# A change to a kernel

A Trainium2 kernel in raw Bass. Each change is traced through the code before it is run; then its result is given, and at the end why.

## The inputs

From the reference program:

~~~python
D_MODEL = 1024
BATCH = 1
SEQ = 1024
DEPTH = 2
DEC_BATCH = 8
DEC_SEQ = 8
PAST_LEN = 1024
PAGE_SIZE = 128
N_A_LAYERS = DEPTH // 2
N_B_LAYERS = DEPTH - N_A_LAYERS
N_HEADS = 16
HEAD_DIM = D_MODEL // N_HEADS
CONV_WIDTH = 3
D_FF = -(-8 * D_MODEL // (3 * 256)) * 256
PLE_DIM = 256
Q_BLOCK = 128
EPS = 1e-6
FORGET_BIAS_INIT = 3.0
kernel_name = "yoco_shortconv_forgetting_attn_step"
_drawn_inputs = setup_inputs
def setup_inputs(seed: int = 0) -> dict:
    key = jax.random.key(seed)
    ks = jax.random.split(key, 28)
    n_pages = PAST_LEN // PAGE_SIZE
    n_used = DEC_BATCH * n_pages
    n_pool = n_used + n_used // 4
    def nrm(k, shape, scale):
        return jax.random.normal(k, shape, jnp.float32) * scale
    return {
        'x_prompt': nrm(ks[0], (BATCH, SEQ, D_MODEL), 1.0),
        'x_sample': nrm(ks[1], (DEC_BATCH, DEC_SEQ, D_MODEL), 1.0),
        'state_conv': nrm(ks[2], (N_A_LAYERS, DEC_BATCH, CONV_WIDTH - 1, D_MODEL), 1.0),
        'cache_k': nrm(ks[3], (n_pool, PAGE_SIZE, N_HEADS, HEAD_DIM), 1.0),
        'cache_v': nrm(ks[4], (n_pool, PAGE_SIZE, N_HEADS, HEAD_DIM), 1.0),
        'cache_logf': jax.nn.log_sigmoid(FORGET_BIAS_INIT + nrm(ks[5], (n_pool, PAGE_SIZE, N_HEADS), 1.0)),
        'page_table': jax.random.permutation(ks[6], n_pool)[:n_used].reshape(DEC_BATCH, n_pages).astype(jnp.int32),
        'p_prompt': nrm(ks[7], (DEPTH, BATCH, SEQ, PLE_DIM), 1.0),
        'p_sample': nrm(ks[8], (DEPTH, DEC_BATCH, DEC_SEQ, PLE_DIM), 1.0),
        'norm_g': 1.0 + nrm(ks[9], (DEPTH, 4, D_MODEL), 0.02),
        'w_in': nrm(ks[10], (N_A_LAYERS, D_MODEL, 3 * D_MODEL), D_MODEL ** -0.5),
        'w_conv': nrm(ks[11], (N_A_LAYERS, CONV_WIDTH, D_MODEL), CONV_WIDTH ** -0.5),
        'w_out': nrm(ks[12], (N_A_LAYERS, D_MODEL, D_MODEL), D_MODEL ** -0.5),
        'g_kv': 1.0 + nrm(ks[13], (D_MODEL,), 0.02),
        'w_k': nrm(ks[14], (D_MODEL, D_MODEL), D_MODEL ** -0.5),
        'w_v': nrm(ks[15], (D_MODEL, D_MODEL), D_MODEL ** -0.5),
        'w_f': nrm(ks[16], (D_MODEL, N_HEADS), D_MODEL ** -0.5),
        'b_f': FORGET_BIAS_INIT + nrm(ks[17], (N_HEADS,), 0.1),
        'w_q': nrm(ks[18], (N_B_LAYERS, D_MODEL, D_MODEL), D_MODEL ** -0.5),
        'w_o': nrm(ks[19], (N_B_LAYERS, D_MODEL, D_MODEL), D_MODEL ** -0.5),
        'w_gate': nrm(ks[20], (DEPTH, D_MODEL, D_FF), D_MODEL ** -0.5),
        'w_up': nrm(ks[21], (DEPTH, D_MODEL, D_FF), D_MODEL ** -0.5),
        'w_down': nrm(ks[22], (DEPTH, D_FF, D_MODEL), D_FF ** -0.5),
        'w_ple': nrm(ks[23], (DEPTH, PLE_DIM, D_MODEL), PLE_DIM ** -0.5),
        'w_ple_gate': nrm(ks[24], (DEPTH, D_MODEL, D_MODEL), D_MODEL ** -0.5),
    }
def setup_inputs(seed=0):
    import zlib
    import numpy as np
    out = dict(_drawn_inputs(seed))
    spreads = {}
    factors = {'g_kv': 2.74}
    for name, (base, spread) in spreads.items():
        noise = np.random.default_rng([zlib.crc32(name.encode()), seed]).standard_normal(out[name].shape)
        drawn = base * np.exp(spread * noise) if base else spread * noise
        out[name] = __import__('jax').numpy.asarray(drawn.astype(out[name].dtype))
    for name, factor in factors.items():
        out[name] = (out[name] * factor).astype(out[name].dtype)
    return out
~~~

## The kernel

This version passes the check below. Parts that the changes do not touch are left out, as marked.

~~~python
from contextlib import ExitStack
import concourse.bass as bass
from concourse import mybir
F32 = mybir.dt.float32
F32R = mybir.dt.float32r
I32 = mybir.dt.int32
ALU = mybir.AluOpType
ACT = mybir.ActivationFunctionType
AX_X = mybir.AxisListType.X
ds = bass.ds
P = 128
D = 1024
C = D // P
SEQ = 1024
NB, NQ = 8, 8
NS = NB * NQ
T = SEQ + NS
H, DH = 16, 64
D_FF = 2816
PLE = 256
PAGE, NPG, POOL = 128, 8, 80
# ... lines 22 to 26 left out
TOKB = [(128 * i, 128) for i in range(8)] + [(SEQ, NS)]
NTB = len(TOKB)
# ... lines 29 to 37 left out
RAWS = 3
HLS = 2
# ... lines 40 to 45 left out
ROW_G, ROW_KV, ROW_CONV, ROW_STATE, NVEC = 0, 8, 9, 12, 28
REG = C * T * 4
B0 = 16640
A_H, A_XH, A_XL, A_Y, A_G = (B0 + i * REG for i in range(5))
A_RAW = B0 + 5 * REG
A_WH = A_RAW + RAWS * 4096
A_STG = A_WH + HLS * 4096
A_RB = A_STG + 8192
A_MISC = A_RB + 4352
def trunk(nc, ins, outs):
# ... lines 56 to 59 left out
     v_sample, logf_sample) = outs
    kT_dram = nc.dram_tensor("kT_scratch", [D, T], F32).ap()
    fsum_dram = nc.dram_tensor("fsum_scratch", [2, H, SEQ], F32R).ap()
    def sb(name, shape, dt, off):
        return nc.alloc_sbuf_tensor_at(name, shape, dt, offset=off)
# ... lines 65 to 103 left out
    off = A_MISC
# ... lines 105 to 114 left out
    ident = misc("ident", [P, P])
# ... lines 116 to 126 left out
    causal_r = sb("causal_r", [P, P], F32R, off + 512)
    ident_r = sb("ident_r", [P, P], F32R, off + 1024)
# ... lines 129 to 131 left out
    lf = misc("lf", [P, NTB, H])
    bf = misc("bf", [H, 1])
    ptab = misc("ptab", [1, NB * NPG], I32)
    segm = misc("segm", [H, NS])
    one16 = misc("one16", [H, 1])
    fsum_new = misc("fsum_new", [H, NS])
    conv_rows = sb("conv_rows", [2 + 2 * NB, D], F32, A_STG)
    fz = sb("fz", [H, T], F32, A_G + 6 * T * 4)
    flog = sb("flog", [H, T], F32, A_G + 7 * T * 4)
    raw_first = sb("raw_first", [P, SEQ], F32, A_XL + 4352)
    raw_next = sb("raw_next", [P, SEQ], F32, A_RAW)
    aug = sb("aug", [P, SEQ], F32, A_RB)
    k_hh = [sb(f"k_hh{i}", [P, SEQ], F32R, A_XH + 16384 * i) for i in range(2)]
    k_low = [sb(f"k_low{i}", [DH + 4, SEQ], F32R, A_XH + 16384 * i + 4096) for i in range(2)]
    q_hl = [sb(f"q_hl{i}", [P, SEQ], F32R, A_XH + 16384 * i + 8192) for i in range(2)]
    q_high = [sb(f"q_high{i}", [DH + 4, SEQ], F32R, A_XH + 16384 * i + 12288) for i in range(2)]
# ... lines 148 to 160 stand in the diff
    v_page = sb("v_page", [P, NPG, D], F32, A_Y)
    sprob = sb("sprob", [P, NK + NS], F32, A_XL)
# ... lines 163 to 177 stand in the diff
    qdiag = [sb(f"qdiag{i}", [P, C, QW], F32, A_STG + 512 + 1024 * i) for i in range(2)]
    SSUM = {"n_ffn0": ssum, "n_kv": ssum_kv, "n_ffn1": ssum}
    PSQ = {"n_ffn0": psq, "n_kv": psq_kv, "n_ffn1": psq}
    with ExitStack() as ctx:
        psum = ctx.enter_context(nc.psum_tensor("psum", [P, 8, 512], F32))
        def sem(name):
            return ctx.enter_context(nc.semaphore(name))
# ... lines 185 to 194 left out
        x_landed = [sem(f"x_landed{i}") for i in range(NTB)]
        vec_tr, vec_done = sem("vec_tr"), sem("vec_done")
        tr_ready = sem("tr_ready")
        tr_act, tr_dve = sem("tr_act"), sem("tr_dve")
# ... lines 199 to 240 left out
        head_landed = [sem(f"head_landed{i}") for i in range(2)]
        head_raw_landed = [sem(f"head_raw_landed{i}") for i in range(2)]
        aug_landed = [sem(f"aug_landed{i}") for i in range(2)]
        low_split = sem("low_split")
# ... lines 245 to 253 stand in the diff
        qbd_zero, qbd_ready = sem("qbd_zero"), sem("qbd_ready")
        kpage_used = sem("kpage_used")
        st_ready, st_act, st_dve = sem("st_ready"), sem("st_act"), sem("st_dve")
        cum_ready, fb_ready = sem("cum_ready"), sem("fb_ready")
        ss_ready, ss_max, ss_exp = sem("ss_ready"), sem("ss_max"), sem("ss_exp")
        sp_step = sem("sp_step")
        spv_done, so_rows = sem("spv_done"), sem("so_rows")
        so_tr, so_taken = sem("so_tr"), sem("so_taken")
        passed = sem("passed")
# ... lines 263 to 292 stand in the diff
        V0 = SLAB0["v"]
        V_END = NT * (BLK0["v"] + 6)
        def v_unit_ready(tb, half):
# ... lines 296 to 340 left out
        def _(sp):
            def cols(w, c0, n=P, k=C):
                return w[:, ds(c0, n)].rearrange("(k p) n -> p k n", p=P)
            def load(n, src, k, width, i=None, per=0):
                slot = n % RAWS
# ... lines 346 to 351 left out
                sp.dma_start(raw[slot][:, :].rearrange("p (k n) -> p k n", k=k), src)\
                    .then_inc(raw_landed[slot], 16)
# ... lines 354 to 390 left out
            def load_raw(g):
                hh, mm = g % 2, g // 2
                sp.dma_start(head_raw(g)[0:DH, :], kT_dram[DH * g:DH * g + DH, 0:SEQ]).then_inc(head_raw_landed[hh], 16)
                sp.dma_start(head_raw(g)[DH:P, :], qo[DH * hh:DH * hh + DH, mm, 0:SEQ]).then_inc(head_raw_landed[hh], 16)
# ... lines 395 to 425 left out
            sp.wait_ge(pv_done, NPAIRS)
            for pg in range(4, NPG):
                load_k(0, pg)
            with sp.Fori(1, NB) as b:
                for pg in range(NPG):
                    sp.wait_ge(kpage_used, b * NPG + (pg + 1 - NPG))
                    load_k(b, pg)
            sp.wait_ge(kpage_used, NB * NPG)
# ... lines 434 to 442 left out
        def _(pool):
# ... lines 444 to 446 left out
            for tb, (t0, n) in enumerate(TOKB):
# ... lines 448 to 456 left out
                if tb == 0:
                    pool.memset(ident[:, :], 0.0).then_inc(consts, 1)
# ... lines 459 to 489 left out
            def store_rows(tr0, prompt, sample):
                for tb, (t0, n) in enumerate(TOKB):
                    pool.wait_ge(tr_act, tr0 + tb + 1)
                    pool.wait_ge(tr_dve, tr0 + tb + 1)
# ... lines 494 to 501 left out
            pool.dma_start(logf_sample.rearrange("b t h -> (b t) h"), lf[P - NS:P, 8, :]).then_inc(f_stored, 16)
# ... lines 503 to 511 left out
            def load_head(g):
                hh, mm = g % 2, g // 2
                keys = kT_dram[DH * g:DH * g + DH, 0:SEQ]
                queries = qo[DH * hh:DH * hh + DH, mm, 0:SEQ]
                if g > 1:
                    pool.wait_ge(s_ready, NI * (g - 1))
                else:
                    pool.wait_ge(slab_used, v_slab_used(2 * C))
                for half in range(2):
                    pool.dma_start(k_hh[hh][DH * half:DH * half + DH, :], keys).then_inc(head_landed[hh], 16)
                if g == 0:
                    pool.wait_ge(slab_used, v_slab_used(2 * C + 2))
                for half in range(2):
                    pool.dma_start(q_hl[hh][DH * half:DH * half + DH, :], queries).then_inc(head_landed[hh], 16)
                if g == 0:
                    pool.wait_ge(slab_used, v_slab_used(V_FIRST_CHUNKS - 1))
                pool.dma_start(q_high[hh][0:DH, :], queries).then_inc(head_landed[hh], 16)
# ... lines 529 to 531 left out
            def low_parts(g):
                hh = g % 2
                pool.wait_ge(head_raw_landed[hh], 32 * (g // 2 + 1))
                pool.wait_ge(head_landed[hh], 80 * (g // 2 + 1))
# ... lines 536 to 541 left out
            def store_v(tb):
                t0, n = TOKB[tb]
                pool.wait_ge(tr_act, TR_V + tb + 1)
                pool.wait_ge(tr_dve, TR_V + tb + 1)
# ... lines 546 to 548 left out
                else:
                    pool.dma_start(v_sample.rearrange("b t h d -> (b t) (h d)"), rows_out[NTB % 2][0:n, :])\
                        .then_inc(rows_stored[NTB % 2], 16)
# ... lines 552 to 564 left out
            def load_v(b):
                for pg in range(NPG):
                    pool.wait_ge(spv_done, b * (NPG + 1) + (pg + 1))
# ... lines 568 to 573 left out
            pool.memset(nexpand[:, :], 0.0).then_inc(consts, 1)
            pool.memset(qsel[:, :], 0.0).then_inc(consts, 1)
            pool.memset(wmask[:, :], 0.0).then_inc(consts, 1)
            pool.wait_ge(consts, 9)
            mask(nexpand[:, :], [[1, H], [0, NQ]], 0, -1, ALU.not_equal, -1.0)
            mask(qsel[:, :], [[0, H], [1, NQ]], 0, -1, ALU.not_equal, 1.0)
            mask(wmask[:, :], [[1, 120]], -56, 0)
            pool.wait_ge(consts, 12)
            mask(wmask[:, :], [[-1, 120]], 56, 1)
            for r in range(2):
                pool.wait_ge(rows_stored[r], 16 * 5)
            for i in range(2):
# ... lines 586 to 592 stand in the diff
                load_head(g)
                load_rows(g)
                low_parts(g)
# ... lines 596 to 603 stand in the diff
            ffn(1)
            for m in range(C - 1):
                pool.wait_ge(y_rows, NT * (m + 1))
                pool.dma_start(y_rows_of(m, 0, 8), yrow[m % 2][:, 0:8, :]).then_inc(y_stored[m % 2], 16)
                pool.dma_start(y_sample_of(m), yrow[m % 2][P - NS:P, 8, :]).then_inc(y_stored[m % 2], 16)
            pool.wait_ge(y_rows, NT * C)
            pool.dma_start(y_sample_of(C - 1), yrow[(C - 1) % 2][P - NS:P, 8, :]).then_inc(last_sample_stored, 16)
# ... lines 611 to 619 left out
        def _(act_e):
            A = nc.scalar.activation
            def hi(n, gain=None, i=None, per=0, multiplied=None):
# ... lines 623 to 632 left out
                if gain is None:
                    A(out[:, :], src[:, :], ACT.Copy).then_inc(hi_ready, 1)
# ... lines 635 to 661 left out
            def joint(name, y_, squares, post_row, pre_row, ffn_slab):
# ... lines 663 to 684 left out
                def first_taken(u, t):
                    t0, n = TILES[t]
                    act_e.wait_ge(acc_ready, ready(b0 + 8, t, True, u))
                    A((act, up_raw)[u][:, t0:t0 + n], acc(u, t), ACT.Copy).then_inc(acc_free, 1)
# ... lines 689 to 736 left out
            def keep_row(q):
                t0, n = TILES[q % NT]
                act_e.wait_ge(row_ready, q + 1)
                A(rbB[:, t0:t0 + n], psum[:, 7, 0:n], ACT.Copy).then_inc(row_kept, 1)
            def take_in(tb):
                t0, n = TOKB[tb]
                act_e.wait_ge(tr_ready, 2 * (TR_X + tb) + 1)
                A(h[:, 0:4, t0:t0 + n], psum[:, X_BANK[tb], :].rearrange("p (c t) -> p c t", c=4)[:, :, 0:n], ACT.Copy)\
                    .then_inc(tr_act, 1)
            def x_high(t):
                t0, n = TILES[t]
                act_e.wait_ge(tr_act, 3 * t + 3)
                act_e.wait_ge(tr_dve, 3 * t + 3)
# ... lines 750 to 764 left out
            def x_row_kept(t):
                t0, n = TILES[t]
                act_e.wait_ge(x_row, t + 1)
                A(rbB[:, t0:t0 + n], psum[:, 6 + t % 2, 0:n], ACT.Copy).then_inc(x_kept, 1)
            def row(tr0, tb, bank=None):
                g, r, n = tr0 + tb, ROWS0[tr0] + tb, TOKB[tb][1]
                bank = 2 * (g % 3) if bank is None else bank
# ... lines 772 to 774 left out
                A(rows_out[r % 2][0:n, 0:512], psum[0:n, bank, :], ACT.Copy).then_inc(tr_act, 1)
# ... lines 776 to 808 left out
            def ffn(layer):
# ... lines 810 to 847 left out
                def p_high(k):
                    t0, t1 = p_group(k)
                    act_e.wait_ge(p_tr, PGRPS * layer + k + 1)
                    A(pT_hi[:, :, t0:t1], psum[:, 6 + k % 2, :].rearrange("p (c t) -> p c t", c=2)[:, :, 0:t1 - t0],
                      ACT.Copy).then_inc(p_hi_ready, 1)
# ... lines 853 to 879 left out
                c0, post_row = layer * 22, ROW_G + 4 * layer + 3
# ... lines 881 to 888 left out
            def ple(layer, last_row):
                n0, b0 = SLAB0[f"pg{layer}"], BLK0[f"pg{layer}"]
                def embedded(m, t):
# ... lines 892 to 895 left out
                    A(emb_of(m, t), item_bank(g, t), ACT.Copy).then_inc(acc_free, 1)
# ... lines 897 to 932 left out
                def split_hi(t):
                    t0, n = TILES[t]
                    act_e.wait_ge(ple_added, NT * (C - 1) + t + 1)
                    A(xs_hi[:, :, t0:t0 + n], h[:, :, t0:t0 + n], ACT.Copy).then_inc(xs_hi_ready, 1)
                def chunk_rows(m, t):
# ... lines 938 to 940 left out
                    A(yrow[m % 2][:, 3 * t:3 * t + 3, :], psum[:, 6 + (NT * m + t) % 2, 0:3 * P]
                      .rearrange("p (b d) -> p b d", b=3), ACT.Copy).then_inc(y_rows, 1)
# ... lines 943 to 976 left out
            A(flog[:, :], flog[:, :], ACT.Exp, scale=-1.0).then_inc(f_act, 1)
            act_e.wait_ge(f_act, 2)
            A(flog[:, :], flog[:, :], ACT.Ln, bias=ones[0:H, :]).then_inc(f_act, 1)
# ... lines 980 to 990 left out
            A(fsum_hi[:, :], fsum[:, :], ACT.Copy).then_inc(f_act, 1)
# ... lines 992 to 994 left out
            A(v_inv[:, :], psum[:, 7, 0:NTB], ACT.Copy).then_inc(v_col_kept, 1)
            act_e.wait_ge(consts, 6)
            A(causal_r[:, :], causal[:, :], ACT.Copy).then_inc(mask_ready, 1)
            A(ident_r[:, :], ident[:, :], ACT.Copy).then_inc(mask_ready, 1)
            hi_v(7)
            hi_v(8)
            def aug_keys(hh):
                A(k_low[hh][DH:DH + 4, :], aug[DH:DH + 4, :], ACT.Copy).then_inc(aug_one, 1)
            def aug_queries(hh):
                A(q_high[hh][DH:DH + 4, :], aug[DH:DH + 4, :], ACT.Copy, scale=-1.0).then_inc(aug_one, 1)
            def value_row(tb):
# ... lines 1006 to 1013 left out
                A(dst, psum[0:n, k, :], ACT.Copy, scale=v_inv[0:n, tb:tb + 1]).then_inc(tr_act, 1)
            act_e.wait_ge(kT_stored, 16)
            act_e.wait_ge(v_col_kept, 1)
            for p in range(V_PASSES):
                for tb in range(3 * p, 3 * p + 3):
                    value_row(tb)
                for s in range(C * p + C + 1, min(C * p + 2 * C + 1, V_PASSES * C)):
# ... lines 1021 to 1023 left out
                        aug_keys(0)
                    elif s == V_FIRST_CHUNKS + 1:
                        aug_queries(0)
                    elif s == V_FIRST_CHUNKS + 3:
# ... lines 1028 to 1061 stand in the diff
            def page_half(pg, count):
                act_e.wait_ge(st_ready, count)
                A(kT[pg // 4][:, 0:4, (pg % 4) * P:(pg % 4 + 1) * P],
                  psum[:, half_bank(pg, 0), :].rearrange("p (c t) -> p c t", c=4), ACT.Copy).then_inc(st_act, 1)
            def sample_exps(b, par):
                act_e.wait_ge(ss_max, b + 1)
                A(sprob[:, 0:NK], psum[:, 2 * par:2 * par + 2, :].rearrange("p a b -> p (a b)"), ACT.Exp,
                  bias=sstat[:, 2:3], accum_out=sstat[:, 3:4]).then_inc(ss_exp, 1)
                A(sprob[:, NK:NK + NS], psum[:, 7, 0:NS], ACT.Exp,
                  bias=sstat[:, 2:3], accum_out=sstat[:, 4:5]).then_inc(ss_exp, 1)
            def sample_probT(b, count):
                act_e.wait_ge(spv_done, b * (NPG + 1) + NPG + 1)
                act_e.wait_ge(st_ready, count + 1)
                A(sprobT[:, 0:4, :], psum[:, 4, :].rearrange("p (c t) -> p c t", c=4), ACT.Copy).then_inc(st_act, 1)
                act_e.wait_ge(st_ready, count + 3)
                A(sprobT[0:NS, 8, :], psum[0:NS, 6, 0:P], ACT.Copy).then_inc(st_act, 1)
            def out_back(b):
                act_e.wait_ge(so_tr, b + 1)
                cols = ds(b * NQ + SEQ, NQ)
                for i in range(2):
                    A(qo_pairs(0, DH, i, cols), po_pairs(0, DH, i), ACT.Copy).then_inc(so_taken, 1)
            def next_in(b, count):
# ... lines 1084 to 1086 left out
                A(lf_pageT[:, 0:512], psum[0:H, 4, :], ACT.Copy).then_inc(st_act, 1)
# ... lines 1088 to 1111 left out
            for t, (t0, n) in enumerate(TILES):
# ... lines 1113 to 1115 left out
                A(xs_hi[:, :, t0:t0 + n], qo[:, :, t0:t0 + n], ACT.Copy).then_inc(xs_hi_ready, 1)
# ... lines 1117 to 1119 left out
        def _(dve):
# ... lines 1121 to 1123 left out
            def lo(n, gain=None, i=None, per=0):
                part_hi, part = w_hi[n % HLS], raw[n % RAWS]
                out = w_lo[n % RAWS]
                dve.wait_ge(hi_ready, n + 1 if i is None else i * per + (n + 1))
                if gain is None:
                    V.tensor_tensor(out[:, :], part[:, :], part_hi[:, :].bitcast(F32), ALU.subtract).then_inc(lo_ready, 1)
# ... lines 1130 to 1157 left out
            def take_in(tb):
                t0, n = TOKB[tb]
                dve.wait_ge(tr_ready, 2 * (TR_X + tb) + 2)
                V.tensor_copy(h[:, 4:8, t0:t0 + n], psum[:, X_BANK[tb] + 1, :].rearrange("p (c t) -> p c t", c=4)[:, :, 0:n])\
                    .then_inc(tr_dve, 1)
            def x_low(t):
                t0, n = TILES[t]
                dve.wait_ge(tr_dve, 3 * t + 3)
# ... lines 1166 to 1173 left out
            def row(tr0, tb, bank=None):
                g, r, n = tr0 + tb, ROWS0[tr0] + tb, TOKB[tb][1]
                bank = 2 * (g % 3) + 1 if bank is None else bank
# ... lines 1177 to 1179 left out
                V.tensor_copy(rows_out[r % 2][0:n, 512:D], psum[0:n, bank, :]).then_inc(tr_dve, 1)
# ... lines 1181 to 1387 left out
            def ffn(layer):
                name = f"ffn{layer}"
                name_n = f"n_{name}"
                n0, b0, c0 = SLAB0[name], BLK0[name], layer * 22
# ... lines 1392 to 1629 left out
            V.memset(aug[DH:DH + 4, :], 1.0).then_inc(aug_one, 1)
            lo_v(7)
            lo_v(8)
            def value_row(tb):
# ... lines 1634 to 1637 left out
                if tb < 8:
                    dst = v_keys[:, tb, 512:D]
                else:
                    dve.wait_ge(fs_stored, 32)
                    dve.wait_ge(rows_stored[1], 16 * 4)
                    dst = rows_out[1][0:n, 512:D]
                V.tensor_scalar(dst, psum[0:n, k, :], v_inv[0:n, tb:tb + 1], None, ALU.mult).then_inc(tr_dve, 1)
# ... lines 1645 to 1648 left out
                for s in range(C * p + C + 1, min(C * p + 2 * C + 1, V_PASSES * C)):
                    lo_v(s)
            dve.wait_ge(tr_act, TR_V + NTB)
# ... lines 1652 to 1690 stand in the diff
                dve.wait_ge(st_ready, count)
                dve.sem_inc(kpage_used, 1)
                V.tensor_copy(kT[pg // 4][:, 4:8, (pg % 4) * P:(pg % 4 + 1) * P],
                              psum[:, half_bank(pg, 1), :].rearrange("p (c t) -> p c t", c=4)).then_inc(st_dve, 1)
            def queries(b, par):
                cols = ds(b * NQ + SEQ, NQ)
                qd = qdiag[par][:, :, :].rearrange("p (j i) n -> p j i n", i=2)
                for i in range(2):
                    copy(qd[0:DH, :, i, 16 * i:16 * i + NQ], qo_pairs(0, DH, i, cols)).then_inc(qbd_ready, 1)
                    copy(qd[DH:P, :, i, 16 * i + NQ:16 * i + 2 * NQ], qo_pairs(DH, P, i, cols)).then_inc(qbd_ready, 1)
            def sample_max(b, par):
# ... lines 1702 to 1704 left out
                V.reduce_max(sstat[:, 1:2], psum[:, 7, 0:NS], AX_X, negate=True).then_inc(sp_step, 1)
# ... lines 1706 to 1712 left out
            def sample_out(b, count, between=None):
                dve.wait_ge(spv_done, b * (NPG + 1) + NPG + 1)
                dve.wait_ge(st_ready, count + 2)
                V.tensor_copy(sprobT[:, 4:8, :], psum[:, 5, :].rearrange("p (c t) -> p c t", c=4)).then_inc(st_dve, 1)
                if between:
                    between()
                dve.wait_ge(spv_done, b * (NPG + 1) + 2 * (NPG + 1))
                V.tensor_scalar(o_rows[:, :], psum[:, 7, 0:2 * P], sstat[:, 6:7], None, ALU.mult).then_inc(so_rows, 1)
            def out_back(b):
                dve.wait_ge(so_tr, b + 1)
                cols = ds(b * NQ + SEQ, NQ)
                for i in range(2):
                    copy(qo_pairs(DH, P, i, cols), po_pairs(DH, P, i)).then_inc(so_taken, 1)
# ... lines 1726 to 1781 left out
        def _(pe):
            M = nc.tensor.matmul
# ... lines 1784 to 1823 left out
            def transposes_in(tr0, src_of):
                for tb, (t0, n) in enumerate(TOKB):
                    g = tr0 + tb
                    if g >= 3:
                        pe.wait_ge(tr_act, g - 2)
                        pe.wait_ge(tr_dve, g - 2)
# ... lines 1830 to 1840 left out
            def x_in(tb):
# ... lines 1842 to 1846 left out
                elif tb > 3:
                    pe.wait_ge(tr_act, tb - 2)
                    pe.wait_ge(tr_dve, tb - 2)
# ... lines 1850 to 1855 left out
            def x_inverse_row(t):
                pe.wait_ge(x_ready, t + 1)
                if t == 0:
                    pe.wait_ge(tr_act, NTB)
                    pe.wait_ge(tr_dve, NTB)
# ... lines 1861 to 2033 left out
            def ffn(layer):
                name = f"ffn{layer}"
                n0, b0, c0 = SLAB0[name], BLK0[name], layer * 22
# ... lines 2037 to 2175 left out
            def key_row(tb):
# ... lines 2177 to 2184 left out
                pe.wait_ge(tr_act, g)
                pe.wait_ge(tr_dve, g)
# ... lines 2187 to 2193 left out
            def forget_rows():
                pe.wait_ge(tr_act, TR_V)
                pe.wait_ge(tr_dve, TR_V)
# ... lines 2197 to 2201 left out
            def inverse_columns():
                pe.wait_ge(f_step, 6)
                nc.tensor.transpose(psum[0:H, 6, 0:P], lf[:, 8, :], ident[:, :]).then_inc(f_tr, 1)
# ... lines 2205 to 2208 left out
            for p in range(V_PASSES):
                for c in range(C):
# ... lines 2211 to 2213 left out
                    for tb in range(3 * p, 3 * p + 3):
                        t0, n = TOKB[tb]
                        xh, xl = xs_hi[:, c, t0:t0 + n], xs_lo[:, c, t0:t0 + n]
                        for half in range(2):
# ... lines 2218 to 2221 left out
                            elif c == 0:
                                pe.wait_ge((tr_act, tr_dve)[half], TR_V + tb - 2)
                            M(psum[0:n, k, :], xh, wh[:, cols], start=c == 0, stop=False)
                            M(psum[0:n, k, :], xh, wl[:, cols], start=False, stop=False)
                            ins = M(psum[0:n, k, :], xl, wh[:, cols], start=False, stop=c == C - 1)
# ... lines 2227 to 2231 left out
                        forget_rows()
                    elif s == 4:
                        inverse_columns()
            pe.wait_ge(mask_ready, 2)
# ... lines 2236 to 2317 stand in the diff
                for half in range(2):
                    if half:
                        pe.wait_ge(st_act, na + 1)
                    elif behind_probs:
# ... lines 2322 to 2324 left out
                    for c in range(4):
                        f0 = (4 * half + c) * P
                        ins = nc.tensor.transpose(psum[:, half_bank(pg, half), c * P:(c + 1) * P], kpage[pg][:, f0:f0 + P],
                                                  ident[:, :])
# ... lines 2329 to 2347 left out
            def forget_terms(out, of, first, last):
                for j in range(4):
                    ins = M(out(j), nexpand[:, rows4(j)], of, start=first, stop=last)
                return ins
            def sample_probs(b, na, nv):
                pe.wait_ge(ss_exp, b * 2 + 4)
                for g in range(3):
# ... lines 2355 to 2357 left out
                    for c in range(4 * g, min(4 * g + 4, 9)):
                        n = P if c < 8 else NS
                        ins = nc.tensor.transpose(psum[0:n, 4 + g, (c % 4) * P:(c % 4 + 1) * P],
                                                  sprob[:, c * P:c * P + n], ident[:, :])
                    ins.then_inc(st_ready, 1)
# ... lines 2363 to 2368 stand in the diff
                        ins = M(psum[rows4(j), 7, 0:2 * P], sprobT[:, pg, rows4(j)],
                                v_page[:, pg, 2 * P * j:2 * P * (j + 1)], start=pg == 0, stop=False)
                    ins.then_inc(spv_done, 1)
                for j in range(4):
                    ins = M(psum[rows4(j), 7, 0:2 * P], sprobT[0:NS, 8, rows4(j)],
                            v_new[:, 2 * P * j:2 * P * (j + 1)], start=False, stop=True)
                ins.then_inc(spv_done, 1)
            def out_back(b):
                pe.wait_ge(so_rows, b + 1)
                for i in range(2):
                    ins = nc.tensor.transpose(psum[:, 7, 2 * P + i * P:2 * P + (i + 1) * P], o_rows[:, i * P:(i + 1) * P],
                                              ident[:, :])
# ... lines 2381 to 2443 left out
def kernel(**inputs):
# ... lines 2445 to 2449 left out
    arrays, ins, outs = {}, [], []
    for name in _INS:
        a = _np.ascontiguousarray(inputs[name])
        arrays[f"in_{name}"] = a
        ins.append(nc.dram_tensor(f"in_{name}", a.shape, _mybir.dt.from_np(a.dtype), kind="ExternalInput").ap())
    for i, shape in enumerate(_OUTS):
        outs.append(nc.dram_tensor(f"out_{i}", shape, F32, kind="ExternalOutput").ap())
# ... lines 2457 to 2459 left out
~~~

## The check

Each version is built for the chip and then run in the instruction-level simulator with its race detector on. The run must end, and the outputs must be finite and agree with the reference within bounds. A version can fail by a data race, a semaphore race, a deadlock, NaN or inf, wrong values, a read of memory that it has not written, or a refusal by the build. The simulator fills memory that was never written with NaN and refuses most reads of bytes that still belong to an earlier tile.

## Change 1, to the kernel above

~~~diff
--- before.py
+++ after.py
@@ -148,13 +148,12 @@
     fsum = sb("fsum", [H, SEQ], F32, A_STG)
     fsum_hi = sb("fsum_hi", [H, SEQ], F32R, A_STG + 4096)
     fsum_lo = sb("fsum_lo", [H, SEQ], F32R, A_STG)
-    prob = [sb(f"prob{i}", [P, SEQ], F32, A_XL + 4736 + 4096 * i) for i in range(2)]
-    probT = [sb(f"probT{i}", [P, 8, P], F32, off) for i, off in
-             enumerate((A_XL, A_XL + 12928, A_XL + 17024, A_XL + 29792))]
+    probT = sb("probT", [P, 36, P], F32, A_XL)
+    rsum = sb("rsum", [P, 2 * 8], F32, A_XL + 18432)
+    rinv = sb("rinv", [P, 2 * 8, 1], F32, A_XL + 18496)
+    nmx = sb("nmx", [P, 8], F32, A_XL + 18560)
+    prob = [sb(f"prob{i}", [P, (1536, 1024)[i]], F32, A_XL + 18688 + 6144 * i) for i in range(2)]
     v_keys = sb("v_keys", [P, 8, D], F32, A_Y)
-    nmx = sb("nmx", [P, 8], F32, A_XL + 4608)
-    rsum = sb("rsum", [P, 2 * 8], F32, A_XL + 4096)
-    rinv = sb("rinv", [P, 2 * 8, 1], F32, A_XL + 4160)
     rinv_row = sb("rinv_row", [P, 512], F32, A_Y + 32768)
     NK = NPG * PAGE
     kT = [sb(f"kT{i}", [P, C, 512], F32, A_XH + 16384 * i) for i in range(2)]
@@ -163,15 +162,15 @@
     o_rows = sb("o_rows", [P, 2 * P], F32, A_STG + 2560)
     sstat = sb("sstat", [P, 8], F32, A_STG + 3584)
     kpage = [sb(f"kpage{i}", [P, D], F32, off) for i, off in
-             enumerate([A_RAW + 4096, A_RAW + 8192, A_WH, A_RB] + [A_XL + 4736 + 4096 * i for i in range(4)])]
-    k_newT = sb("k_newT", [P, C, NS], F32, A_XL + 21120)
+             enumerate([A_RAW + 4096, A_RAW + 8192, A_WH, A_RB] + [A_XL + 4352 + 4096 * i for i in range(4)])]
+    k_newT = sb("k_newT", [P, C, NS], F32, A_XL + 30240)
     lf_page = sb("lf_page", [P, NB * NPG, H], F32, A_STG + 4096)
-    nexpand = sb("nexpand", [H, P], F32, A_XL + 23680)
-    qsel = sb("qsel", [NQ, P], F32, A_XL + 24192)
-    wmask = sb("wmask", [NQ, 120], F32, A_XL + 24704)
-    cum_new = [sb(f"cum_new{i}", [H, NS], F32, A_XL + 25184 + 256 * i) for i in range(2)]
-    v_new = sb("v_new", [NS, D], F32, A_XL + 25696)
-    sprobT = sb("sprobT", [P, NPG + 1, P], F32, A_XL + 29792)
+    nexpand = sb("nexpand", [H, P], F32, A_XL + 32288)
+    qsel = sb("qsel", [NQ, P], F32, A_XL + 32800)
+    wmask = sb("wmask", [NQ, 120], F32, A_XL + 33312)
+    cum_new = [sb(f"cum_new{i}", [H, NS], F32, A_XL + 33792 + 256 * i) for i in range(2)]
+    v_new = sb("v_new", [NS, D], F32, A_XL + 20736)
+    sprobT = sb("sprobT", [P, NPG + 1, P], F32, A_XL + 24832)
     cum = sb("cum", [H, NK], F32, A_RAW)
     lf_pageT = sb("lf_pageT", [H, NK], F32, A_WH + 4096)
     QW = 32
@@ -245,9 +244,8 @@
         s_ready, s_max, exp_done = sem("s_ready"), sem("s_max"), sem("exp_done")
         pt_ready, pt_act, pt_dve = sem("pt_ready"), sem("pt_act"), sem("pt_dve")
         pv_done, rinv_s, o_taken = sem("pv_done"), sem("rinv_s"), sem("o_taken")
-        rinv_spread, rinv_row_ready = sem("rinv_spread"), sem("rinv_row_ready")
         tab_landed = sem("tab_landed")
-        new_landed = sem("new_landed")
+        new_landed, v_new_landed = sem("new_landed"), sem("v_new_landed")
         kpage_landed = [sem(f"kpage_landed{i}") for i in range(NPG)]
         vpage_landed = [sem(f"vpage_landed{i}") for i in range(NPG)]
         lfpage_landed = sem("lfpage_landed")
@@ -263,30 +261,42 @@
         block = ctx.enter_context(nc.Block())
         TR_X, TR_K, TR_V = 0, NTB, 2 * NTB
         ROWS0 = {TR_K: 0, TR_V: NTB - 8}
-        QBS = (7, 6, 1, 0, 5, 4, 3, 2)
+        QBS = (7, 3, 6, 0, 5, 1, 4, 2)
         NI = len(QBS)
         NITEMS, NPAIRS = NI * H, NI * H // 2
-        NG, HEADG = [], 0
-        for _qb in QBS:
-            NG.append(HEADG)
-            HEADG += 1 + (_qb > 3)
+        NGROUPS = NITEMS // 2
+        BLOCKS0 = (0, 12, 20, 28)
+        PAIRS = ((7, 6), (1, 0), (5, 4), (3, 2))
+        BLOCK_OF = {7: 0, 3: 8, 6: 12, 0: 19, 5: 20, 1: 26, 4: 28, 2: 33}
+        HEAD_SLOTS = 10
+        SPREAD_SLOT = 2
+        SLOTS = ((0, 1, 3), (4, 5), (6, 7), (8, 9))
+        def slot_of(G, j):
+            return HEAD_SLOTS * (G // 4) + SLOTS[G % 4][j]
+        def spread_slot(g):
+            return HEAD_SLOTS * (g + 1) + (SPREAD_SLOT if g < H - 1 else 0)
+        def turned(slot):
+            return slot + 1 - (slot >= SPREAD_SLOT)
+        def taken(slot):
+            return slot // 2 + 1 - (slot % 2 == 0 and slot >= SPREAD_SLOT)
+        def prob_cols(i):
+            n0 = 0 if i % 2 == 0 else QBS[(i - 1) % NI] + 1
+            return n0 * P, (n0 + QBS[i % NI] + 1) * P
         def qo_pairs(p0, p1, i, cols):
             return qo[p0:p1, :, cols].rearrange("p (j i) n -> p j i n", i=2)[:, :, i, :]
         def po_pairs(p0, p1, i):
             h0 = 16 * i + (NQ if p0 else 0)
             return psum[p0:p1, 7, 2 * P + i * P:2 * P + (i + 1) * P].rearrange("p (j n) -> p j n", j=4)[:, :, h0:h0 + NQ]
-        S_AT = (0, 2, 4, 0, 1, 3, 0, 2)
-        S_BACK = (2, 2, 5, 3, 3, 3, 3, 3)
+        def s_at(i):
+            if i % NI == 1:
+                return 4, 0
+            return (0, 2)[i // 2 % 2], prob_cols(i)[0]
+        def both_of(i):
+            return i + 1 if i % NI < 2 else i // 2 * 2 + 2
         def s_view(i):
             nk = (QBS[i % NI] + 1) * P
-            b = S_AT[i % NI]
-            return psum[:, b, 0:nk] if nk <= 512 else psum[:, b:b + 2, :].rearrange("p a b -> p (a b)")[:, 0:nk]
-        def groups(i):
-            nb = QBS[i % NI] + 1
-            g = HEADG * (i // NI) + NG[i % NI]
-            return [(g, 0, nb)] if nb <= 4 else [(g, 0, 4), (g + 1, 4, nb - 4)]
-        def groups_through(i):
-            return groups(i)[-1][0] + 1
+            b, c0 = s_at(i)
+            return psum[:, b, 0:nk] if i % NI == 1 else psum[:, b:b + 2, :].rearrange("p a b -> p (a b)")[:, c0:c0 + nk]
         def o_view(u, qb):
             return psum[DH * u:DH * u + DH, 7, P * (qb // 2):P * (qb // 2) + P]
         V_PASSES, V_UNITS = 3, 6
@@ -586,7 +596,6 @@
                 pool.memset(qdiag[i][:, :, :], 0.0).then_inc(qbd_zero, 1)
             pool.dma_start(k_newT[:, :, :], kT_dram[:, SEQ:T].rearrange("(c p) t -> p c t", p=P))\
                 .then_inc(new_landed, 16)
-            pool.dma_start(v_new[:, :], v_sample.rearrange("b t h d -> (b t) (h d)")).then_inc(new_landed, 16)
             pool.wait_ge(tab_landed, 16)
             pool.wait_ge(qbd_zero, 2)
             for g in range(3, H):
@@ -596,8 +605,9 @@
                 if g < 3 + 8:
                     store_v(g - 3)
             pool.wait_ge(pv_done, NPAIRS)
-            pool.wait_ge(pt_ready, HEADG * H)
+            pool.wait_ge(pt_ready, turned(HEAD_SLOTS * H))
             pool.wait_ge(v_stored, 16 * 8)
+            pool.dma_start(v_new[:, :], v_sample.rearrange("b t h d -> (b t) (h d)")).then_inc(v_new_landed, 16)
             with pool.Fori(0, NB) as b:
                 load_v(b)
             joint(SLAB0["ffn1"])
@@ -1028,34 +1038,38 @@
                         aug_keys(1)
                         A(warm[:, 5:6], eps_c[:, :], ACT.Exp)
             def exps(i):
-                act_e.wait_ge(s_max, i + 1)
-                if i >= 2:
-                    act_e.wait_ge(pt_ready, groups_through(i - 2))
-                A(prob[i % 2][:, 0:(QBS[i % NI] + 1) * P], s_view(i), ACT.Exp, bias=nmx[:, i % 4:i % 4 + 1],
+                act_e.wait_ge(s_max, both_of(i))
+                if i >= 4:
+                    act_e.wait_ge(pt_ready, turned(slot_of(i // 2 - 2, -1)))
+                c0, c1 = prob_cols(i)
+                A(prob[i // 2 % 2][:, c0:c1], s_view(i), ACT.Exp, bias=nmx[:, i % 4:i % 4 + 1],
                   accum_out=rsum[:, i % 16:i % 16 + 1]).then_inc(exp_done, 1)
-            def take_probT(i):
-                for g, kb, nb in groups(i):
-                    if g % 2 == 0:
-                        act_e.wait_ge(pt_ready, g + 1)
-                        if i >= 4:
-                            act_e.wait_ge(pv_done, i // 2 - 1)
-                        A(probT[i % 4][:, kb:kb + nb, :], psum[:, 5, 0:nb * P].rearrange("p (c t) -> p c t", c=nb),
-                          ACT.Copy).then_inc(pt_act, 1)
+            def take_probT(G):
+                for j in range(len(SLOTS[G % 4])):
+                    slot, k = slot_of(G, j), BLOCKS0[G % 4] + 4 * j
+                    if G % 4 == 0 and j == 2 and G:
+                        take_rinv(G // 4 - 1)
+                    if slot % 2:
+                        continue
+                    act_e.wait_ge(pt_ready, turned(slot))
+                    if G >= 4:
+                        act_e.wait_ge(pv_done, 4 * (G // 4) - (3 if G % 4 == 0 else 0))
+                    A(probT[:, k:k + 4, :], psum[:, 5, :].rearrange("p (c t) -> p c t", c=4), ACT.Copy).then_inc(pt_act, 1)
             def take_rinv(g):
-                act_e.wait_ge(rinv_spread, g + 1)
+                act_e.wait_ge(pt_ready, turned(spread_slot(g)))
                 if g:
                     act_e.wait_ge(o_taken, g)
-                A(rinv_row[:, :], psum[:, 5, :], ACT.Copy).then_inc(rinv_row_ready, 1)
-            exps(0)
-            for i in range(NITEMS):
-                if i + 1 < NITEMS:
-                    exps(i + 1)
-                take_probT(i)
-                if i == 0:
+                A(rinv_row[:, :], psum[:, 5, :], ACT.Copy).then_inc(pt_act, 1)
+            for i in range(4):
+                exps(i)
+            for G in range(NGROUPS):
+                take_probT(G)
+                if G == 0:
                     act_e.wait_ge(acc_ready, V_END)
                     aug_queries(1)
-                if i % NI == 0 and i:
-                    take_rinv(i // NI - 1)
+                if G + 2 < NGROUPS:
+                    exps(2 * G + 4)
+                    exps(2 * G + 5)
             take_rinv(H - 1)
             act_e.sem_inc(st_act, 1 + 2)
             act_e.sem_inc(ss_exp, 2)
@@ -1652,39 +1666,44 @@
             dve.wait_ge(tr_dve, TR_V + NTB)
             dve.sem_inc(acc_free, V_PASSES * V_UNITS)
             def maxes(i):
-                dve.wait_ge(s_ready, i + 1)
+                dve.wait_ge(s_ready, both_of(i))
                 V.reduce_max(nmx[:, i % 4:i % 4 + 1], s_view(i), AX_X, negate=True).then_inc(s_max, 1)
-            def take_probT(i):
-                for g, kb, nb in groups(i):
-                    if g % 2:
-                        dve.wait_ge(pt_ready, g + 1)
-                        if i >= 4:
-                            dve.wait_ge(pv_done, i // 2 - 1)
-                        V.tensor_copy(probT[i % 4][:, kb:kb + nb, :],
-                                      psum[:, 6, 0:nb * P].rearrange("p (c t) -> p c t", c=nb)).then_inc(pt_dve, 1)
+            def take_probT(G, j):
+                slot, k = slot_of(G, j), BLOCKS0[G % 4] + 4 * j
+                if slot % 2 == 0:
+                    return
+                dve.wait_ge(pt_ready, turned(slot))
+                if G >= 4:
+                    dve.wait_ge(pv_done, 4 * (G // 4) - (3 if G % 4 == 0 and j < 2 else 0))
+                V.tensor_copy(probT[:, k:k + 4, :], psum[:, 6, :].rearrange("p (c t) -> p c t", c=4)).then_inc(pt_dve, 1)
             def inverse(g):
                 dve.wait_ge(exp_done, NI * (g + 1))
                 c = NI * (g % 2)
                 V.reciprocal(rinv[:, c:c + NI, 0], rsum[:, c:c + NI]).then_inc(rinv_s, 1)
             def normed(g):
                 dve.wait_ge(pv_done, NI // 2 * (g + 1))
-                dve.wait_ge(rinv_row_ready, g + 1)
+                dve.wait_ge(pt_act, taken(spread_slot(g)))
                 r0 = DH * (g % 2)
                 for u in range(2):
                     ins = V.tensor_tensor(qo[r0:r0 + DH, g // 2, 0:SEQ].rearrange("p (j i n) -> p j i n", j=4, i=2)[:, :, 1 - u, :],
                                           psum[DH * u:DH * u + DH, 7, :].rearrange("p (j n) -> p j n", j=4),
                                           rinv_row[DH * u:DH * u + DH, :].rearrange("p (j n) -> p j n", j=4), ALU.mult)
                 ins.then_inc(o_taken, 1)
-            maxes(0)
-            maxes(1)
-            for i in range(NITEMS):
-                if i + 2 < NITEMS:
-                    maxes(i + 2)
-                if i % NI == 1 and i > 1:
-                    normed(i // NI - 1)
-                take_probT(i)
-                if i % NI == NI - 1:
-                    inverse(i // NI)
+            for i in range(4):
+                maxes(i)
+            for G in range(NGROUPS):
+                if G + 2 < NGROUPS:
+                    maxes(2 * G + 4)
+                take_probT(G, 0)
+                take_probT(G, 1)
+                if G + 2 < NGROUPS:
+                    maxes(2 * G + 5)
+                if G % 4 == 0:
+                    take_probT(G, 2)
+                    if G:
+                        normed(G // 4 - 1)
+                elif G % 4 == 3:
+                    inverse(G // 4)
             normed(H - 1)
             dve.sem_inc(st_dve, 1 + 1)
             def page_half(pg, count):
@@ -2236,82 +2255,89 @@
             pe.wait_ge(f_step, 8)
             def scores(i):
                 g, qb = i // NI, QBS[i % NI]
-                hh, b = g % 2, S_AT[i % NI]
+                hh, (b, c0) = g % 2, s_at(i)
                 if i % NI == 0:
                     pe.wait_ge(aug_landed[hh], 32 * (g // 2 + 1))
                     pe.wait_ge(low_split, 2 * g + 2)
-                if i >= S_BACK[i % NI]:
-                    pe.wait_ge(exp_done, i - S_BACK[i % NI] + 1)
+                if i % 2 == 0 and i >= 4:
+                    pe.wait_ge(exp_done, i - 2)
                 qs = slice(qb * P, (qb + 1) * P)
-                for part in range((qb + 4) // 4):
-                    k0 = 512 * part
+                for k0 in range(0, (qb + 1) * P, 512):
                     k1 = min(k0 + 512, (qb + 1) * P)
                     diag = k1 == (qb + 1) * P
-                    out = psum[:, b + part, 0:k1 - k0]
+                    bank, o0 = b + (c0 + k0) // 512, (c0 + k0) % 512
+                    out = psum[:, bank, o0:o0 + k1 - k0]
                     M(out, q_hl[hh][:, qs], k_hh[hh][:, k0:k1], start=True, stop=False)
                     M(out, q_high[hh][:, qs], k_low[hh][:, k0:k1], start=False, stop=not diag)
                     if diag:
-                        M(psum[:, b + part, k1 - k0 - P:k1 - k0], ident_r[:, :], causal_r[:, :], start=False,
+                        M(psum[:, bank, o0 + k1 - k0 - P:o0 + k1 - k0], ident_r[:, :], causal_r[:, :], start=False,
                           stop=True).then_inc(s_ready, 1)
-            def transpose_probs(i):
-                pe.wait_ge(exp_done, i + 1)
-                for g, kb, nb in groups(i):
-                    if g >= 2:
-                        pe.wait_ge((pt_act, pt_dve)[g % 2], g // 2)
-                    if i % NI == 1 and i > 1 and g % 2 == 0:
-                        pe.wait_ge(rinv_row_ready, i // NI)
-                    for c in range(nb):
-                        ins = nc.tensor.transpose(psum[:, 5 + g % 2, c * P:(c + 1) * P],
-                                                  prob[i % 2][:, (kb + c) * P:(kb + c + 1) * P], ident[:, :])
-                    ins.then_inc(pt_ready, 1)
-            def outputs(p):
-                head = 2 * p // NI
-                if p % (NI // 2) == 0 and p:
+            def transpose_probs(G, j):
+                slot = slot_of(G, j)
+                pe.wait_ge(exp_done, 2 * G + (1 if 4 * j + 4 <= QBS[2 * G % NI] + 1 else 2))
+                if slot >= 2 and not (slot % 2 == 0 and slot == SPREAD_SLOT + 2):
+                    pe.wait_ge((pt_act, pt_dve)[slot % 2], taken(slot - 2))
+                elif slot >= 2:
+                    pe.wait_ge(pt_act, taken(0))
+                for c in range(4):
+                    ins = nc.tensor.transpose(psum[:, 5 + slot % 2, c * P:(c + 1) * P],
+                                              prob[G % 2][:, (4 * j + c) * P:(4 * j + c + 1) * P], ident[:, :])
+                ins.then_inc(pt_ready, 1)
+            def outputs(head, p, slot):
+                if p == 0 and head:
                     pe.wait_ge(o_taken, head)
-                through = groups_through(2 * p + 1)
-                pe.wait_ge(pt_act, (through + 1) // 2)
-                pe.wait_ge(pt_dve, through // 2)
-                qb = [QBS[(2 * p + u) % NI] for u in range(2)]
+                pe.wait_ge(pt_act, taken(slot - slot % 2))
+                pe.wait_ge(pt_dve, taken(slot - 1 + slot % 2))
+                qb = PAIRS[p]
                 for c in range(qb[0] + 1):
                     for u in range(2):
                         if c <= qb[u]:
-                            ins = M(o_view(u, qb[u]), v_keys[:, c, DH * head:DH * head + DH], probT[(2 * p + u) % 4][:, c, :],
+                            ins = M(o_view(u, qb[u]), v_keys[:, c, DH * head:DH * head + DH], probT[:, BLOCK_OF[qb[u]] + c, :],
                                     start=c == 0, stop=c == qb[u])
                 ins.then_inc(pv_done, 1)
             def spread(g):
                 pe.wait_ge(rinv_s, g + 1)
-                pe.wait_ge(pt_act, HEADG // 2 * (g + 1) + (1 if g < H - 1 else 0))
-                for k in range(0, NI, 2):
+                pe.wait_ge(pt_act, taken(spread_slot(g) - 2))
+                for pair in PAIRS:
                     for u in range(2):
-                        qb = QBS[k + u]
-                        ins = M(psum[DH * u:DH * u + DH, 5, P * (qb // 2):P * (qb // 2) + P],
-                                rinv[:, NI * (g % 2) + k + u, :].broadcast_to([P, DH]), ident[:, :], start=True, stop=True)
-                ins.then_inc(rinv_spread, 1)
+                        k = QBS.index(pair[u])
+                        ins = M(psum[DH * u:DH * u + DH, 5, P * (pair[u] // 2):P * (pair[u] // 2) + P],
+                                rinv[:, NI * (g % 2) + k, :].broadcast_to([P, DH]), ident[:, :], start=True, stop=True)
+                ins.then_inc(pt_ready, 1)
             pe.wait_ge(tr_act, TR_V + NTB - 2)
             pe.wait_ge(tr_dve, TR_V + NTB - 2)
             scores(0)
-            pe.wait_ge(tr_act, TR_V + NTB - 1)
-            pe.wait_ge(tr_dve, TR_V + NTB - 1)
-            scores(1)
             pe.wait_ge(tr_act, TR_V + NTB)
             pe.wait_ge(tr_dve, TR_V + NTB)
-            for i in range(NITEMS):
-                if i + 2 < NITEMS:
-                    scores(i + 2)
-                transpose_probs(i)
-                if i % 2 == 0 and i:
-                    outputs(i // 2 - 1)
-                if i % NI == 0 and i:
-                    spread(i // NI - 1)
-            outputs(NPAIRS - 1)
+            for i in range(1, 4):
+                scores(i)
+            for G in range(NGROUPS):
+                g = G // 4
+                if G + 2 < NGROUPS:
+                    scores(2 * G + 4)
+                    scores(2 * G + 5)
+                for j in range(2):
+                    transpose_probs(G, j)
+                if G % 4 == 0:
+                    if g:
+                        outputs(g - 1, 2, slot_of(G - 1, 1))
+                        outputs(g - 1, 3, slot_of(G - 1, 1))
+                        spread(g - 1)
+                    transpose_probs(G, 2)
+                elif G % 4 == 2:
+                    outputs(g, 0, slot_of(G - 1, 1))
+                elif G % 4 == 3:
+                    outputs(g, 1, slot_of(G - 1, 1))
+            outputs(H - 1, 2, slot_of(NGROUPS - 1, 1))
+            outputs(H - 1, 3, slot_of(NGROUPS - 1, 1))
             spread(H - 1)
             pe.sem_inc(st_ready, 3)
             pe.sem_inc(spv_done, NPG + 1)
-            pe.wait_ge(pt_act, HEADG * H // 2)
-            pe.wait_ge(pt_dve, HEADG * H // 2)
+            pe.wait_ge(pt_act, taken(spread_slot(H - 1)))
+            pe.wait_ge(pt_dve, taken(HEAD_SLOTS * H - 1))
             pe.wait_ge(o_taken, H)
             pe.wait_ge(consts, 13)
-            pe.wait_ge(new_landed, 32)
+            pe.wait_ge(new_landed, 16)
             pe.wait_ge(lfpage_landed, 16 * NB * NPG)
             def page(b, pg, na, nv, behind_probs=False):
                 pe.wait_ge(kpage_landed[pg], b * 16 + 16)
@@ -2363,6 +2389,8 @@
             def sample_pv(b, na, nv):
                 pe.wait_ge(st_act, na + 3)
                 pe.wait_ge(st_dve, nv + 2)
+                if b == 0:
+                    pe.wait_ge(v_new_landed, 16)
                 for pg in range(NPG):
                     pe.wait_ge(vpage_landed[pg], b * 16 + 16)
                     for j in range(4):
~~~

### Trace

1. The hunks in diff order.
 - Layout, A_XL: one `probT` of 36 blocks. `rsum`, `rinv` and `nmx` move to 18432, 18496 and 18560. `prob` is 6144 and 4096 bytes.
 - Layout for the sample part: `kpage[4..7]`, `k_newT`, `nexpand`, `qsel`, `wmask`, `cum_new`, `v_new` and `sprobT` move.
 - Semaphores: `rinv_spread` and `rinv_row_ready` go, `v_new_landed` comes.
 - Index tables: new `QBS`, slots, `turned`, `taken`, `prob_cols`, `s_at`, `both_of`.
 - Pool: the `v_new` load moves behind the waits that end attention.
 - ACT, DVE and PE: attention loops by groups of two items. Score banks are 0-4, transposes use 5 and 6, outputs use 7.
 - PE tail: `new_landed` 16, and a `v_new_landed` wait in `sample_pv`.

2. Layout in bytes from A_XL, where REG is 8*1088*4 = 34816.
 - Attention: `probT` 0-18432, `rsum` 18432-18496, `rinv` 18496-18560, `nmx` 18560-18592, `prob0` 18688-24832, `prob1` 24832-28928.
 - Sample part: `sprob` 0-4352, `kpage[4..7]` 4352-20736, `v_new` 20736-24832, `sprobT` 24832-29440, `k_newT` 30240-32288, `nexpand` to 32800, `qsel` to 33312, `wmask` to 33792, `cum_new` to 34304.
 - Everything ends inside REG. The sample buffers do not overlap each other. `k_newT`, loaded during attention, starts above 28928.
 - `kpage[7]` is 16640-20736, so it covers `rsum`, `rinv` and `nmx`. The old `kpage[4]` began at 4736, above the old `rinv` (4160-4224) and `nmx` (4608). This overlap is new and is taken up in step 9.

3. Score banks.
 - Item 0 (qb 7) fills banks 0-1 and item 1 (qb 3) fills bank 4.
 - Item 2 (qb 6) takes 896 columns from bank 2, and item 3 (qb 0) starts at `prob_cols` 896, which is bank 3 at column 384.
 - Items 4 and 5 take 0-768 and 768-1024 of banks 0-1. Items 6 and 7 take 0-640 and 640-1024 of banks 2-3.
 - No matmul crosses a bank: for item 7 `o0` is 128 and the width is 384.
 - Could `start=True` of item 5 spoil item 4 in bank 1? The PSUM page says it clears bits, not data. Item 4's group has already ended with `stop`, so its data stays.
 - Could an engine read bank 1 while PE writes it? `maxes(4)` waits `both_of(4)` = 6, and `exps(4)` waits `s_max` 6. Both readers are kept apart.
 - `scores(4)` waits `exp_done` 2, `scores(6)` waits 4, and `scores(8)` waits 6. Each frees the pair of banks. Item 9's bank 4 was last read by `exps(1)`.

4. Slots.
 - Head 0 has slots 0, 1, 3, 4 to 9. `turned` gives 1, 2, 3, 4 to 9.
 - Head 1 has 10, 11, the spread at 12, then 13. `turned(12)` is 12, and PE issues transposes 10 and 11, `spread(0)`, then 13. This agrees.
 - Even slots taken by ACT are 0, 4, 6, 8, 10, 12, and `taken(12)` = 6. Odd slots: `taken(9)` = 5.
 - Slot 4 waits `taken(0)` = 1 by its special case. Slot 14 waits `taken(12)` = 6, and `spread(0)` waits `taken(10)` = 5. Each bank is free when rewritten.
 - The last spread is slot 160: `turned` 160 and `taken` 80. PE's final `pt_dve` value is `taken(159)` = 80, with five odd slots per head over 16 heads. The counts close.

5. `probT` reuse.
 - G%4 = 0 writes blocks 0-11 (qb 7 and 3), the next group 12-19, then 20-27, then 28-35.
 - For head 1, slots 10 and 11 wait `pv_done` 4-3 = 1. Blocks 0-7 are read only by pair (7,6), so that is enough. Slot 13 rewrites blocks 8-11 of qb 3, read by pair 3, and waits 4. Later groups wait 4.
 - `outputs(g, 0)` waits for slot 5, which covers blocks 0-7 and 12-18. `outputs(g, 1)` waits for slot 7, covering blocks 19, 26 and 27. The last pairs wait for slot 9. Reads follow writes.

6. `prob`, `nmx` and `rsum` reuse.
 - `exps(4)` waits `turned(3)` = 3, the last transpose of group 0, before writing `prob[0]`. Column 1024 upward exists only in `prob[0]`, and G%4 = 0 is always even.
 - Slots 0 and 1 need only item 0, and their wait is `exp_done` 1. Group 1's j = 1 needs block 7, and its wait is 4.
 - `maxes(4)` rewrites `nmx[0]` after `s_ready` 6, whose scores waited `exp_done` 2. `maxes(8)` comes after `scores(8)`, which waited 6.
 - `exps(16)` rewrites `rsum[0]` after `maxes(16)`, issued in G = 6, behind `inverse(0)` on DVE. The DVE page warns that program order alone does not make a same-engine read-after-write safe. Here the writer is ACT, held by `s_max` of a later DVE instruction.

7. Is there a cycle? In G = 4, PE runs scores 12 and 13, transposes 10 and 11, `outputs(0,2)` and `outputs(0,3)` after slots 8 and 9, `spread(0)`, then slot 13 after slot 11. DVE does `maxes(12)`, slot 11 (`pv_done` 1 is already met), `maxes(13)`, slot 13, then `normed(0)` after `pt_act` 6. ACT takes slot 10, then the row. `outputs(1,0)` in G = 6 needs `o_taken` 1, which nothing later delays. No cycle appears. The end in G = 63 has no further scores and drains.

8. Moved small constants. `nexpand`, `qsel` and `wmask` now lie in chunk 7 of the A_XL region, where they used to lie in chunk 5. The V passes read `xs_lo`, whose address is left out, and so are the Pool waits before those memsets. No fault is drawn. `v_new` is loaded after `pt_ready` 160, which follows every transpose out of `prob0`, and `sample_pv` waits `v_new_landed` 16 before its read.

9. Who still uses `rinv` when `kpage[7]` lands?
 - SP runs `sp.wait_ge(pv_done, NPAIRS)`, then `for pg in range(4, NPG): load_k(0, pg)`. `pv_done` reaches 128 at the end of `outputs(H - 1, 3, ...)`.
 - After that PE runs `spread(H - 1)`, whose matmuls read `rinv[:, NI * (g % 2) + k, :]`. With g = 15 the columns are 8-15, bytes 18528-18560.
 - `kpage[7]` writes 16640-20736 on every partition. Its DMA needs only `pv_done` 128, which does not cover the spread.
 - Does something else cover it? `spread` waits `rinv_s` 16 and `pt_act` 79, and SP waits neither in the printed lines. `inverse(15)` on DVE follows `take_probT(63, 1)`. PE's last outputs wait only for that copy, so the reciprocal that reads `rsum` and writes `rinv` is not ordered with the DMA either.
 - The body of `load_k` is left out. It also serves pages 0-3 before this point, and the printed wait for the region is `pv_done`. Pool's load has the extra `pt_ready` wait that covers the spread, and SP's has none.
 - The DMA has a first-byte latency of about 0.6 µs, so values may come out right. Nothing in the printed lines orders the two accesses.

10. Weighing. Slots, banks, `probT` reuse and counts close. The riskiest place is `kpage[7]` over `rsum` and `rinv`: its write is released before the last reciprocal and the last `spread` have used those bytes. No deadlock or wrong index was found. The forecast is a data race in SBUF between the SP page load and `spread(H - 1)` or `inverse(H - 1)`. The remaining doubt is the unprinted body of `load_k`.

Verdict before the run: it fails with a data race (chance of passing: 17 in 100).

### Result

The version failed with a data race.

~~~text
RaceCondition: Single-core race (core 0)
WRITE(kpage7_165) without proper synchronization with prior op READ(rsum_145) which is DVE instruction #1584, but this WRITE is only synchronized with DVE instructions through #1583. The current op is SDMA packets on HWDGE queue of SP (qSPDynamicHW) engines 0,1,2,3,4,5,6,7,8,9,10,11,12,13,14,15 (#252 on engine 0).
Prior Instruction I-7940 : DVE Reciprocal wait:S[exp_done]>=128 out=[dt.float32@rinv_146_set+8:[[16, 128], [1, 8]]] in=[dt.float32@rsum_145_set+8:[[16, 128], [1, 8]]]  update:S[rinv_s]++1
Current Instruction I-1531 :  SP DMACopy out=[dt.float32@kpage7_165_set:[[1024, 128], [1, 1024]], R64[SP_bcreg0_lo:SP_bcreg0_hi]] in=[dt.float32@in_cache_k_set:R[SP_tmp_1529][[1024, 128], [1, 1024]], R64[SP_bcreg0_lo:SP_bcreg0_hi]] queue=qSPDynamicHW mode=Copy oob_is_err=True cce_op=AluOpType.bypass single_packet=False ant_dge_precooked=True  update:S[kpage_landed7]+=16
~~~

## Trying a fix

Step 9 found this fault: DVE #1584, `inverse(15)` after `exp_done` 128, reads `rsum` at 18528-18560, while `kpage7` covers 16640-20736 and SP is ordered only through #1583. SP needs `pt_ready` 160, the increment of `spread(15)`, which waits `rinv_s` 16.

~~~diff
--- before.py
+++ after.py
@@ -435,4 +435,5 @@
                             .then_inc(lfpage_landed, 16)
             sp.wait_ge(pv_done, NPAIRS)
+            sp.wait_ge(pt_ready, turned(HEAD_SLOTS * H))
             for pg in range(4, NPG):
                 load_k(0, pg)
~~~

Sixteen heads give 9 transposes and one spread each, so `pt_ready` ends at 160 and `turned(160)` is met. Its last increment follows the reciprocal through `rinv_s` and the final reads of `rinv`, which closes the race for `kpage7`. The last spread needs no page load, so no cycle arises. Remaining risk lies in the sample part, which the failed run had not reached: `if b == 0` in `sample_pv` may meet a loop register. Chance of passing: 85 in 100.

The patched version passed the check.

The pass confirms that waiting for the last spread closes the reported race; the patched version was not run on a chip. It cures the fault and also orders the `spread(15)` reads of `rinv`. Only `kpage[7]` needs the wait, so pages 4-6 lose their overlap with that spread. The try's "`rsum` at 18528-18560" is false: columns 8-15 are 18464-18496; 18528-18560 is `rinv`. The `if b == 0` worry guessed at left-out lines.

## Why change 1 failed

The waits that release a DMA's write must cover the earlier reads and writes by other engines of every byte written; the message shows this broken for the reciprocal's read of `rsum`. The original SP wait was the same, but `rsum`, `rinv` and `nmx` then lay below `kpage[4]`, which began at 4736. The Trainium skill's DMA page says that semaphore waits are made on the issuing sequencer, so a chip has no other guard. Its results could be wrong, though DMA latency may hide the fault (not run).

The trace in hindsight. The forecast was right, and step 9 decided it.

Step 9 is false in "`pv_done` reaches 128" and "needs only `pv_done` 128": `NPAIRS` is 8*16/2 = 64, and 128 is the `exp_done` count. It is also false in "wait only for that copy", since the last outputs wait for `pt_act` 79 as well. The finding stands without either.

Steps 8 and 9 met left-out lines, the address of `xs_lo` and the body of `load_k`. The failure settles that `load_k` adds no wait covering the reciprocal. No run showed the second pair, `spread(H - 1)` on `rinv`; in the patched version SP's wait covers it.

To carry over. When buffers are laid out again over memory that a later phase loads, compare each load's release semaphore with the last read and write of every buffer beneath it, including accesses that the instruction counted by the semaphore does not wait for.
